# A change to a kernel

A Trainium2 kernel in Tile. Each change is traced through the code before it is run; then its result is given, and at the end why.

## The inputs

From the reference program:

~~~python
D_MODEL = 1024
BATCH = 1
SEQ = 256
DEPTH = 2
N_MEM = 256
MLSTM_HEADS = 4
MLSTM_HEAD_DIM = D_MODEL // 16
MLSTM_WIDTH = MLSTM_HEADS * MLSTM_HEAD_DIM
MLSTM_CHUNK = 64
MLSTM_CONV = 4
CONF_CHANNELS = D_MODEL // 4
CONF_KERNEL = 31
FOX_HEADS = 8
FOX_HEAD_DIM = D_MODEL // 16
FOX_WIDTH = FOX_HEADS * FOX_HEAD_DIM
FOX_BLOCK = 128
MIX_WIDTH = MLSTM_WIDTH + CONF_CHANNELS + FOX_WIDTH
XATTN_HEADS = 4
XATTN_HEAD_DIM = D_MODEL // 8
XATTN_WIDTH = XATTN_HEADS * XATTN_HEAD_DIM
D_FF = ((8 * D_MODEL // 3) + 255) // 256 * 256
N_EXPERTS = 8
TOP_K = 2
EXPERT_FF = D_FF
N_DENSE_LAYERS = (DEPTH + 1) // 2
N_MOE_LAYERS = DEPTH // 2
EPS = 1e-6
IN_SPLITS = (2 * MLSTM_WIDTH, MLSTM_WIDTH, MLSTM_WIDTH, MLSTM_HEADS, MLSTM_HEADS,
             2 * CONF_CHANNELS, FOX_WIDTH, FOX_WIDTH, FOX_WIDTH, FOX_HEADS)
IN_WIDTH = sum(IN_SPLITS)
IN_SPLIT_IDX = tuple(int(i) for i in np.cumsum(IN_SPLITS)[:-1])
kernel_name = "hybrid_mlstm_conformer_fox_moe_block"
~~~

The reference program's inputs, by name, type and shape:

~~~text
x: float32 [1, 256, 1024]
mem: float32 [1, 256, 1024]
norm_mix_w: float32 [2, 1024]
w_in: float32 [2, 1024, 3088]
mlstm_conv_w: float32 [2, 4, 512]
mlstm_conv_b: float32 [2, 512]
mlstm_b_i: float32 [2, 4]
mlstm_b_f: float32 [2, 4]
mlstm_norm_w: float32 [2, 256]
conf_conv_w: float32 [2, 31, 256]
conf_conv_b: float32 [2, 256]
conf_ln_w: float32 [2, 256]
conf_ln_b: float32 [2, 256]
fox_b_f: float32 [2, 8]
w_out: float32 [2, 1024, 1024]
norm_xattn_w: float32 [2, 1024]
norm_mem_w: float32 [2, 1024]
xattn_w_q: float32 [2, 1024, 512]
xattn_w_kv: float32 [2, 1024, 1024]
xattn_w_o: float32 [2, 512, 1024]
norm_ffn_w: float32 [2, 1024]
ffn_w_gate: float32 [1, 1024, 2816]
ffn_w_up: float32 [1, 1024, 2816]
ffn_w_down: float32 [1, 2816, 1024]
router_w: float32 [1, 1024, 8]
moe_w_gate: float32 [1, 8, 1024, 2816]
moe_w_up: float32 [1, 8, 1024, 2816]
moe_w_down: float32 [1, 8, 2816, 1024]
norm_final_w: float32 [1024]
~~~

## The kernel

This version passes the check below. Parts that the changes do not touch are left out, as marked.

~~~python
from contextlib import ExitStack, nullcontext
from itertools import chain, cycle, islice, repeat
import concourse.bass as bass
import concourse.tile as tile
from concourse import mybir
F32 = mybir.dt.float32
F32R = mybir.dt.float32r
BF16 = mybir.dt.bfloat16
I32 = mybir.dt.int32
AF = mybir.ActivationFunctionType
ALU = mybir.AluOpType
AX = mybir.AxisListType
PSUM = bass.MemoryType.PSUM
P = 128
T = 256
NT = T // P
D = 1024
KD = D // P
DEPTH = 2
FF = 2816
NFC = FF // 256
E = 8
EPS = 1e-6
NEG = -1e30
MAGIC = 1597463007.0
NSP = 132
NORMS = {"mix": 90, "xattn": 98, "mem": 106, "ffn": 114}
WOUT = (2, 3, 1, 0)
SEQ = ("ffmffcmf", "mcmmmcm")
# ... lines 30 to 36 stand in the diff
C = 64
NSHORT = 4
PLACES = (None, 0, 4, 1, 5, 2, 6, 3)
GROUPS = ((0,), (1, 2), (3, 4), (5, 6), (7,))
KEEP = 20
def run(gen):
    for _ in gen:
        pass
def order(pattern, **gens):
    for c in pattern:
        yield from islice(gens[c], 1)
class Norm:
    pass
class Halves:
    def __init__(self, *tiles):
        self.tiles = tiles
    def __getitem__(self, at):
        p, s = at
        h = s.start // 1024
        return self.tiles[h][p, s.start - h * 1024:s.stop - h * 1024]
class Trunk:
    def __init__(self, ctx, tc, a, out):
# ... lines 59 to 66 left out
    def weight_order(self):
        a, o = self.a, []
        rows = lambda w, j: w[j * 256:(j + 1) * 256, :].rearrange("(k p) n -> p k n", p=P)
        xk = lambda l, j: (("xk", l, j), a["xk"][l, j])
        for l in range(DEPTH):
# ... lines 72 to 80 left out
            o += [(("out", l, j), rows(a["w_out"][l], j)) for j in WOUT]
# ... lines 82 to 85 left out
            o += [(("xo", l, j), rows(a["xattn_w_o"][l], j)) for j in range(2)]
            if l == 0:
                o += [xk(l + 1, 0)]
            if l % 2 == 0:
                m = l // 2
                gu = [(("gu", l, fc, k), a["ffn_gu"][m, fc, k]) for fc in range(NFC) for k in range(2)]
                dn = [(("dn", l, fc), rows(a["ffn_w_down"][m], fc)) for fc in range(NFC)]
            else:
                m = l // 2
                gu = [(("gu", l, q * NFC + fc, k), self.expert_gu(m, q, fc, k))
                      for q in range(E) for fc in range(NFC) for k in range(2)]
                dn = [(("dn", l, q * NFC + fc), self.expert_dn(m, q, fc)) for q in range(E) for fc in range(NFC)]
# ... lines 98 to 106 left out
    def expert_gu(self, m, q, fc, hf):
        gu = self.a["moe_gu"]
        if q == 0:
            return gu[m, E - 1, fc, hf]
        return lambda: gu[m, bass.ds(self.ids[PLACES[q]], 1), fc, hf].rearrange("o p n -> p (o n)")
    def expert_dn(self, m, q, fc):
        dn = self.a["moe_w_down"]
        if q == 0:
            return dn[m, E - 1, fc * 256:(fc + 1) * 256, :].rearrange("(k p) n -> p k n", p=P)
        return lambda: dn[m, bass.ds(self.ids[PLACES[q]], 1), fc * 256:(fc + 1) * 256, :].rearrange(
            "o (k p) n -> p (o k) n", p=P)
    def load(self, src):
        src = src() if callable(src) else src
        slot = self.free.pop(0)
        st = slot()
        dst = st.rearrange("p (a b) -> p a b", b=src.shape[2]) if len(src.shape) == 3 else st
        self.fetched = self.nc.sync.dma_start(dst, src)
        return slot, st
    def halves(self, name):
        return Halves(*[next(self.pools[name]).tile([P, 1024], F32R, name=name) for _ in range(2)])
    def halve(self, slot, st):
# ... lines 128 to 136 left out
        self.free.append(slot)
        return wh, wl
    def spare(self):
        tile = self.big("wsp", F32, (P, 2048))
        self.free.append(lambda: tile)
        return self.free[-1]
    def stage(self):
        while self.free and self.nload < len(self.order):
            if self.free[0] is self.kept and self.nload >= len(self.order) - KEEP:
                self.free.pop(0)
# ... lines 147 to 160 left out
    def post(self, n, where, step):
        self.due.setdefault((self.now + n, where), []).append(step)
# ... lines 163 to 166 left out
    def high(self, i, q):
# ... lines 168 to 172 left out
        _, st, wh, _ = self.parts[i]
        s = slice(q * 1024, (q + 1) * 1024)
        self.nc.scalar.activation(wh[:, s], st[:, s], AF.Copy)
    def low(self, i, q):
        if i not in self.parts:
            return
        slot, st, wh, wl = self.parts[i]
# ... lines 180 to 182 left out
        if q == 1:
# ... lines 184 to 186 left out
            self.free.append(slot)
            self.stage()
    def slot(self, key, *products):
        t = self.nused
        assert self.order[t][0] == key, (self.order[t][0], key)
        self.now += 1
        if t + 1 < len(self.order) and t + 1 >= self.nsplit and t + 1 not in self.parts:
            self.high(t + 1, 0)
            self.high(t + 1, 1)
        self.places("act")
        self.high(t + 2, 0)
        self.low(t + 1, 0)
        self.places("dve mid", "act mid")
        self.high(t + 2, 1)
        self.low(t + 1, 1)
        w = self.ready.pop(key)
        products[0](*w)
        self.places("pe mid")
        products[1](*w)
        self.places("pe")
        self.nused += 1
    def rest(self):
        self.now += 1
        self.places("act", "dve mid", "act mid", "pe mid", "pe")
    def build(self):
# ... lines 212 to 220 stand in the diff
        self.sm = pool("sm", 4)
        self.t8 = pool("t8", 6)
        self.nr = pool("nr", 2)
        self.prm = const.tile([P, DEPTH, NSP], F32, name="prm")
        nc.sync.dma_start(self.prm, a["prm"].rearrange("l p n -> p l n"))
        x = self.x = const.tile([P, NT, D], F32, name="x")
        for i in range(NT):
            nc.sync.dma_start(x[:, i, :], a["x"][0, i * P:(i + 1) * P, :])
        self.onesb = const.tile([P, P], BF16, name="onesb")
        nc.gpsimd.memset(self.onesb, 1.0)
        self.warm(WARM[0])
        with tc.tile_pool(name="mid", bufs=1) as self.md, tc.tile_pool(name="wkb", bufs=2) as self.wb:
            with tc.tile_pool(name="tmp", bufs=1) as tmp:
                ii = tmp.tile([P, P], I32, name="ii")
                nc.gpsimd.iota(ii, pattern=[[1, P]], base=0, channel_multiplier=-1)
                jf = tmp.tile([P, P], F32, name="jf")
                nc.vector.tensor_copy(jf, ii)
                self.ident = const.tile([P, P], F32, name="ident")
                nc.vector.tensor_scalar(self.ident, jf, 0.0, None, op0=ALU.is_equal)
                self.identb = self.md.tile([P, P], BF16, name="identb")
                nc.vector.tensor_copy(self.identb, self.ident)
                self.mask_up = self.md.tile([P, P], BF16, name="mask_up")
# ... lines 243 to 263 left out
                self.slots = const.tile([P, P], BF16, name="slots")
                nc.vector.tensor_copy(self.slots, sl)
                ei = tmp.tile([P, E, E], I32, name="ei")
                nc.gpsimd.iota(ei, pattern=[[1, E], [-1, E]], base=0, channel_multiplier=0)
                ef = tmp.tile([P, E, E], F32, name="ef")
                nc.vector.tensor_copy(ef, ei)
                self.before = const.tile([P, E, E], F32, name="before")
                nc.vector.tensor_scalar(self.before, ef, 0.0, None, op0=ALU.is_gt)
            self.norm = self.begin("mix", 0)
            blocks = [(i, b) for i in range(NT) for b in range(2)]
            with tc.manual_schedule(engines={mybir.EngineType.Activation, mybir.EngineType.DVE}):
                square = lambda i, b: self.square(x[:, i, b * 512:(b + 1) * 512], self.norm.ss[:, i, b:b + 1])
                for q in blocks[:2]:
                    square(*q)
                for i, b in blocks:
                    self.turn(self.norm, x[:, i, :], i, b)
                self.warm(WARM[1])
                self.ahead(1)
                for q in blocks[2:]:
                    square(*q)
                self.diagonals(self.norm)
                self.ahead(2)
            for l in range(DEPTH):
                self.mixer(l)
                self.xattn(l)
# ... lines 289 to 296 stand in the diff
            self.xg = [self.big("xg", shape=(P, 2 * KD * P)) for _ in range(2)]
            self.spare()
            self.kept = self.spare()
            self.moe(0, 1)
    def warm(self, n):
        if n:
            ps = self.psum(name="wm")
            for _ in range(n):
                self.nc.tensor.matmul(ps[:, 0:P], self.onesb, self.onesb, start=True, stop=True)
    def paced(self):
        return self.tc.issue_after(self.mark.ins) if self.mark is not None else nullcontext()
    def urgent(self):
        return self.tc.high_priority(URGENT)
    def weave(self, main, fill, gap):
        main, fill = iter(main), iter(fill)
        while True:
            with self.urgent():
                if next(main, None) is None:
                    return
            t = 0.0
            while t < gap:
                c = next(fill, None)
                if c is None:
                    break
                t += c
    def psum(self, shape=(P, 512), name="ps"):
        return self.ps.tile(list(shape), F32, name=name, tag="ps")
    def big(self, name, dt=F32R, shape=(P, KD, T)):
        return self.t8.tile(list(shape), dt, name=name, tag="t8")
    def m4(self, name, shape):
        return self.md.tile(list(shape), F32, name=name, tag="m4", bufs=5)
    def m2(self, name, shape, dt=F32):
        return self.md.tile(list(shape), dt, name=name, tag="m2", bufs=6)
    def b2(self, name, shape, dt=F32):
        return self.wb.tile(list(shape), dt, name=name, tag="b2", bufs=6)
    def b1(self, name, shape, dt=F32):
        return self.wb.tile(list(shape), dt, name=name, tag="b1", bufs=6)
# ... lines 334 to 340 left out
    def split(self, hi, lo, src, scale=None):
        self.split_hi(hi, src, scale)
        self.split_lo(hi, lo, src, scale)
    def split_hi(self, hi, src, scale=1.0):
        return self.nc.scalar.activation(hi, src, AF.Copy, scale=1.0 if scale is None else scale)
    def split_lo(self, hi, lo, src, scale=None):
        if scale is None:
            self.nc.vector.tensor_tensor(lo, src, hi.bitcast(F32), op=ALU.subtract)
        else:
            self.nc.vector.scalar_tensor_tensor(lo, src, scale, hi.bitcast(F32), op0=ALU.mult, op1=ALU.subtract)
    def rsqrt(self, v, n, y=None):
        nc, sm = self.nc, self.sm
        if y is None:
# ... lines 354 to 358 left out
        for _ in range(3):
# ... lines 360 to 363 left out
    def square(self, src, ss):
        junk = self.nr.tile([P, 512], BF16, name="junk", bufs=1)
        self.nc.scalar.activation(junk, src, AF.Square, scale=1.0 / 32, accum_out=ss)
    def begin(self, name, l):
# ... lines 368 to 370 left out
        n.h = [self.big(f"hT{s}") for s in "hl"]
        n.ss = self.nr.tile([P, NT, 2], F32, name="ss")
        n.col = n.row = n.dg = None
        n.keep = self.md if name == "mem" else self.nr
        n.todo = []
        return n
    def turn(self, n, src, i, b):
        nc = self.nc
        ps = self.psum((P, 4, P), "hnt")
# ... lines 380 to 382 left out
        for k, o in enumerate(parts):
            self.turned = self.split_hi(n.h[0][o], ps[:, k, :], n.w[:, o[1]:o[1] + 1])
        for k, o in enumerate(parts):
            self.split_lo(n.h[0][o], n.h[1][o], ps[:, k, :], n.w[:, o[1]:o[1] + 1])
    def columns(self, n, col=None):
        if n.col is None:
            v = self.nr.tile([P, NT], F32, name="ssv")
            self.nc.vector.scalar_tensor_tensor(v, n.ss[:, :, 0], EPS, n.ss[:, :, 1], op0=ALU.add, op1=ALU.add)
            n.col = self.rsqrt(v, NT, n.keep.tile([P, NT], F32, name="ncol") if col is None else col)
        return n.col
    def diagonals(self, n):
        n.dg = [self.nr.tile([P, P], F32, name="ndg") for _ in range(NT)]
# ... lines 395 to 397 left out
    def rows(self, n):
        if n.row is None:
            ps = self.psum(name="nrow")
            n.row = n.keep.tile([P, T], F32, name="nrow")
            for i, dg in enumerate(n.dg or self.diagonals(n)):
                self.nc.tensor.matmul(ps[:, i * P:(i + 1) * P], self.ones, dg, start=True, stop=True)
            self.nc.scalar.activation(n.row, ps[:, 0:T], AF.Copy)
        return n.row
    def both(self, n):
        return self.rows(n)[:, None, :].to_broadcast([P, 2, T])
# ... lines 408 to 435 left out
    def scaled(self, n, dst, j, sc=None):
        def post(ps):
            o = dst[:, 2 * j:2 * j + 2, :]
            if sc is None:
                self.mark = self.nc.vector.tensor_tensor(o, ps, self.both(n), op=ALU.mult)
            else:
                self.mark = self.nc.vector.scalar_tensor_tensor(o, ps, sc, self.both(n), op0=ALU.mult, op1=ALU.mult)
        return post
# ... lines 444 to 447 left out
    def fm(self, key, hT, post):
        wh, wl = self.w(*key)
        ps = self.psum((P, 2, T), "fm")
# ... lines 451 to 457 left out
        post(ps)
    def tm(self, keys, hT, post):
        ps = [self.psum(name="tm") for _ in range(NT)]
        for hf in range(2):
            wh, wl = self.w(*keys[hf])
            for i in range(NT):
# ... lines 464 to 470 left out
                if hf == 1:
                    post(i, ps[i])
    def project(self, keys, chunks, cT, last, norm):
        ps = [[self.psum(name="pr") for _ in range(2)] for _ in range(NT)]
# ... lines 475 to 487 left out
        for j in range(nk - last):
# ... lines 489 to 491 left out
        ws = [self.w(*keys[j]) for j in range(nk - last, nk)]
        for i in range(NT):
            for j in range(nk - last, nk):
                yield from part(i, j, ws[j - nk + last])
    def residual(self, i, n, ps, norm):
        xs = self.x[:, i, n * 512:(n + 1) * 512]
        with self.urgent():
            self.nc.vector.tensor_tensor(xs, xs, ps, op=ALU.add)
        self.square(xs, norm.ss[:, i, n:n + 1])
        norm.todo.append(lambda: self.turn(norm, self.x[:, i, :], i, n))
    def gate_weights(self, l):
        gw = self.m2("gwp", (P, KD, 64))
        self.nc.sync.dma_start(gw, self.a["w_gate"][l])
        g = [self.m2(f"gw{s}", (P, KD, 64), F32R) for s in "hl"]
        with self.tc.issue_after(self.halved.ins):
            self.split_hi(g[0], gw)
        self.split_lo(g[0], g[1], gw)
        return g, self.prm[0:12, l, 122:124]
    def gate_rows(self, psg, gb):
        nc, md = self.nc, self.md
        zg = md.tile([64, T], F32, name="zg")
        nc.vector.tensor_tensor(zg, psg[0:64, 0:T], self.rows(self.norm)[0:64, :], op=ALU.mult)
# ... lines 514 to 519 left out
        nc.scalar.activation(self.sm.tile([1, 1], F32, name="tab", bufs=1), lf[0:1, 0:1], AF.Exp)
# ... lines 521 to 539 left out
    def gate_cols(self):
# ... lines 541 to 543 left out
        ps = self.psum(name="gc")
# ... lines 545 to 549 left out
    def attend(self, heads, scores, values, lead):
# ... lines 551 to 573 left out
        def turn(h):
            pe, n = st[h]
            pt = self.psum(name="pt")
# ... lines 577 to 592 left out
    def fox(self, cat, fq, fk, fv):
        nc = self.nc
        po, made = {}, {}
        def scores(h):
            if h % 2 == 0:
                pair(h)
            return made.pop(h), ((0, 128), (128, 384)), 1.0
        def pair(h):
            ps = [self.psum(name="fs") for _ in range(2)]
# ... lines 602 to 615 left out
            made[h], made[h + 1] = ps
        def values(h, pT):
            if h % 2 == 0:
                po[h // 2] = self.psum(name="po")
            o = po[h // 2][(h % 2) * 64:(h % 2) * 64 + 64, 0:256]
# ... lines 621 to 623 left out
            if h % 2:
                c = 4 + h // 2
                self.split(cat[0][:, c, :], cat[1][:, c, :], po.pop(h // 2)[:, 0:256])
# ... lines 627 to 639 left out
    def conf_norm(self, cat, hc, lw, lb):
        nc, sm = self.nc, self.sm
        pm = self.psum(name="lm")
# ... lines 643 to 649 left out
        pc = self.psum(name="lv")
# ... lines 651 to 657 left out
        dg = [self.b1("dg", (P, P)) for _ in range(NT)]
# ... lines 659 to 661 left out
        pr = self.psum(name="lr")
# ... lines 663 to 672 left out
    def mlstm(self, cat, qk, v1, so, nw):
        nc, sm = self.nc, self.sm
        psh = [self.psum(name="mh") for _ in range(NT)]
        pv = [p[:, 0:260].rearrange("p (h d) -> p h d", d=65) for p in psh]
        sws = {}
        for h in range(5):
            if h < 4:
                pw = self.psum(name="mw")
# ... lines 681 to 687 left out
                if h % 2 == 0:
                    made = [self.psum(name="ms") for _ in range(2)]
                    for s in range(NT):
                        for k in range(2):
                            r = slice(k * 64, k * 64 + 64)
                            o = made[k][:, 0:256] if s == 0 else made[k][:, 256:384]
                            nc.tensor.matmul(o, qk[r, 2 + h // 2, s * P:(s + 1) * P], qk[r, h // 2, s * P:T],
                                             start=True, stop=True)
                ps = made[h % 2]
# ... lines 697 to 725 left out
        for i in range(NT):
            ps = self.psum(name="mt")
# ... lines 728 to 730 left out
            for c, o in enumerate(parts):
                self.split_hi(cat[0][o], ps[:, c * P:(c + 1) * P], nw[:, c:c + 1])
            for c, o in enumerate(parts):
                self.split_lo(cat[0][o], cat[1][o], ps[:, c * P:(c + 1) * P], nw[:, c:c + 1])
        yield 1.0
    def mixer(self, l):
# ... lines 737 to 749 left out
        cat = [self.big(f"cat{s}") for s in "hl"]
# ... lines 751 to 753 left out
        def glu(j):
            def post(ps):
                ag = self.b2("ag", (P, 2, T))
                nc.vector.tensor_tensor(ag, ps, self.both(norm), op=ALU.mult)
                sg = self.b1("sg", (P, T))
                nc.scalar.activation(sg, ag[:, 1, :], AF.Tanh, scale=0.5)
                nc.vector.scalar_tensor_tensor(u[:, j, 30:], sg, 1.0, ag[:, 0, :], op0=ALU.add, op1=ALU.mult)
            return post
        def conv(j):
            def post(ps):
                for b in range(2):
                    c = 2 * j + b
                    pad = self.b1("pad", (P, 3 + T))
                    nc.gpsimd.memset(pad[:, 0:3], 0.0)
                    nc.vector.tensor_tensor(pad[:, 3:], ps[:, b, :], self.rows(norm), op=ALU.mult)
                    cv = self.b1("cv", (P, T))
                    nc.vector.tensor_scalar(cv, pad[:, 3:], mw[:, c, 3:4], mb[:, c:c + 1], op0=ALU.mult, op1=ALU.add)
                    for t in range(3):
                        nc.vector.scalar_tensor_tensor(cv, pad[:, t:t + T], mw[:, c, t:t + 1], cv,
                                                       op0=ALU.mult, op1=ALU.add)
                    th = self.b1("th", (P, T))
                    nc.scalar.activation(th, cv, AF.Tanh, scale=0.5)
                    nc.vector.scalar_tensor_tensor(qk[:, c, :], th, 1.0, cv, op0=ALU.add, op1=ALU.mult)
            return post
# ... lines 778 to 794 left out
        psg = self.psum(name="gates")
# ... lines 796 to 821 left out
        mid = self.xk(l, 0) if l == 0 else iter(())
        run(taps)
        norm = self.conf_norm(cat, hc, lw, lb)
        self.weave(order(SEQ[0], f=attn, m=heads, c=norm), mid, 0.8)
        run(mid)
        self.weave(order(SEQ[1], c=norm, m=heads), islice(wout, 16), 0.8)
        run(wout)
    def xattn(self, l):
# ... lines 830 to 839 left out
        ox = [self.big(f"ox{s}", shape=(P, 4, T)) for s in "hl"]
        def scores(h):
            ps = self.psum(name="xs")
# ... lines 843 to 846 left out
        def values(h, pT):
            po = self.psum(name="xo")
            v = pT.rearrange("p (i m t) -> p m i t", i=2, m=2)
            for m in range(2):
                nc.tensor.matmul(po[:, 0:T], vx[:, m, h * P:(h + 1) * P], v[:, m], start=m == 0, stop=m == 1)
            self.split(ox[0][:, h, :], ox[1][:, h, :], po[:, 0:T])
# ... lines 853 to 855 left out
        if l == DEPTH - 1:
            self.o = self.spare()().rearrange("p (i d) -> p i d", i=NT)
            self.spare()
# ... lines 859 to 867 left out
    def dense(self, j, l):
# ... lines 869 to 876 left out
        ps = [[self.psum(name="fd") for _ in range(2)] for _ in range(NT)]
        def down(fc, hh, hl):
            wh, wl = self.w("dn", l, fc)
            for i in range(NT):
                ts = slice(i * P, (i + 1) * P)
                for n in range(2):
                    for k in range(2):
                        fs = slice(k * 1024 + n * 512, k * 1024 + (n + 1) * 512)
                        self.mm3(ps[i][n], hh[:, k, ts], hl[:, k, ts], wh[:, fs], wl[:, fs],
                                 fc == 0 and k == 0, fc == NFC - 1 and k == 1)
                    if fc == NFC - 1:
# ... lines 888 to 890 left out
        for fc in range(NFC):
            hid = [self.b2(f"hid{s}", (P, 2, T), F32R) for s in "hl"]
            for k in range(2):
                def post(gu):
                    g = self.m2("g", (P, 2, T))
                    nc.vector.tensor_tensor(g, gu, self.both(norm), op=ALU.mult)
                    s = self.b1("fs", (P, T))
                    nc.scalar.activation(s, g[:, 0, :], AF.Silu)
                    nc.vector.tensor_tensor(s, s, g[:, 1, :], op=ALU.mult)
                    self.split(hid[0][:, k, :], hid[1][:, k, :], s)
                run(self.fm(("gu", l, fc, k), hT, post))
                if k == 0 and todo:
                    down(*todo.pop(0))
            todo.append((fc, *hid))
# ... lines 905 to 911 left out
    def route(self, hT, fill):
        nc, md = self.nc, self.md
        pl = self.psum((P, NT, 2, E), name="rt")
# ... lines 915 to 923 left out
        g1, g2 = [self.wb.tile([P, 256], F32, name="es")[:, 0:NT * E * E].rearrange("p (i e f) -> p i e f", i=NT, e=E)
                  for _ in range(2)]
# ... lines 926 to 937 left out
        pp = self.psum(name="rt")
# ... lines 939 to 947 left out
    def sort(self, pos, gates, pp):
# ... lines 949 to 952 left out
        space = lambda n: self.wb.tile([P, 256], F32, name="es")[:, 0:n * F * F]
# ... lines 954 to 984 left out
        nc.vector.scalar_tensor_tensor(mx, num[:, 1, NSHORT - 1:NSHORT], float(P - C), num[:, 1, F - 1:F],
                                       op0=ALU.add, op1=ALU.max)
        nc.vector.tensor_tensor(mx, mx, cnt[:, E - 1:E], op=ALU.max)
        mxi = md.tile([P, 1], I32, name="mxi")
        nc.vector.tensor_copy(mxi, mx)
        self.ids = [nc.values_load(ids[0:1, r:r + 1], engines=[mybir.EngineType.SP], min_val=0, max_val=F - 1)
                    for r in range(F)]
        return *out, cap, mxi
    def moe(self, j, l):
        tc, nc, a, md, wb, sm = self.tc, self.nc, self.a, self.md, self.wb, self.sm
        hm = [md.tile([P, NT, D], F32R, name=f"hm{s}") for s in "hl"]
        norm = self.norm
        twice = md.tile([P, 2, C], BF16, name="twice")
        eye = md.tile([P, C], F32, name="eye")
        xs = md.tile([P, 2 * KD * C], F32R, name="xs")
        def halves(i, n):
            s = slice(n * 512, (n + 1) * 512)
            self.split(hm[0][:, i, s], hm[1][:, i, s], self.x[:, i, s])
        with tc.manual_schedule(engines={mybir.EngineType.DVE}), self.urgent():
            self.flush(norm)
            halves(0, 0)
# ... lines 1006 to 1011 stand in the diff
        def gather(lists, xg):
            oh = lists[0][0]
            lo = C if lists[0][1] else 0
            w = len(lists) * P - lo
            ohs = oh.rearrange("p i n s -> p i (n s)")
            xg = [t.rearrange("p (k s t) -> p k s t", s=2, t=C) if short else t.rearrange("p (s k t) -> p k s t", s=2, t=P)
                  for t, (_, short) in zip(xg, lists)]
            xr = wb.tile([P, len(lists)], F32, name=f"xr{len(lists)}")
            at = [slice(m * P + (C if short else 0), (m + 1) * P) for m, (_, short) in enumerate(lists)]
            ps = {}
            def products(k):
                ps[k] = self.psum(name="xg")
                for s in range(2):
                    for i in range(NT):
                        nc.tensor.matmul(ps[k][:, lo:lo + w], hm[1 - s][:, i, k * P:(k + 1) * P], ohs[:, i, lo:lo + w],
                                         start=s == 0 and i == 0, stop=s == 1 and i == NT - 1)
            def highs(k):
                for t, c in zip(xg, at):
                    self.split_hi(t[:, k, 0], ps[k][:, c], norm.w[:, k:k + 1])
            def lows(k):
                for t, c in zip(xg, at):
                    self.split_lo(t[:, k, 0], t[:, k, 1], ps[k][:, c], norm.w[:, k:k + 1])
            def scales():
                ps["r"] = self.psum(name="xr")
                for m in range(len(lists)):
                    for i in range(NT):
                        nc.tensor.matmul(ps["r"][:, m:m + 1], oh[:, i, m, :].bitcast(F32), rms[:, i:i + 1],
# ... lines 1039 to 1041 left out
            def steps():
                for k in range(KD):
                    products(k)
# ... lines 1045 to 1049 left out
            def spread(n):
                for k in range(KD):
                    self.post(n + k, "pe", lambda k=k: products(k))
                    self.post(n + k + 1, "act mid", lambda k=k: highs(k))
                    self.post(n + k + 2, "dve mid", lambda k=k: lows(k))
                self.post(n + KD, "pe", scales)
                self.post(n + KD + 1, "dve mid", keep_scales)
            return xg, xr, steps, spread
        turns, downs, adds = [], [], []
        def behind():
            for q in (turns, downs, adds):
                if q:
                    q.pop(0)()
        def drain():
            while turns or downs or adds:
                behind()
        def later(step):
            downs.append(step)
            if len(downs) == 1:
                downs.insert(0, lambda: None)
        def evacuate(ps, oh, gate):
            y = []
# ... lines 1072 to 1082 stand in the diff
            for i in range(NT):
                adds.append(lambda i=i: scatter(i, oT, y, gate))
        def scatter(i, oT, y, gate):
            ts = slice(i * P, (i + 1) * P)
            for n in range(2):
                pz = self.psum(name="ez")
                nc.tensor.matmul(pz, oT[:, ts], y[n][1], start=True, stop=False)
                nc.tensor.matmul(pz, oT[:, ts], y[n][0], start=False, stop=True)
                xs = self.x[:, i, n * 512:(n + 1) * 512]
                nc.vector.scalar_tensor_tensor(xs, pz, gate(i), xs, op0=ALU.mult, op1=ALU.add)
        def expert(gu, dn, x, xr, oh, gate):
            ps = [self.psum(name="ed") for _ in range(2)]
            def turn(fc, s):
                pt = self.psum((P, 2, P), "et")
                for k in range(2):
                    nc.tensor.transpose(pt[:, k, :], s[:, k * P:(k + 1) * P], self.ident)
                hh = wb.tile([P, 2, P], F32R, name="ehh", bufs=3)
                hl = wb.tile([P, 2, P], F32R, name="ehl", bufs=3)
                self.split(hh, hl, pt)
                later(lambda: down(fc, hh, hl))
            def down(fc, hh, hl):
                wh, wl = dn(fc)
                for n in range(2):
                    for k in range(2):
                        fs = slice(k * 1024 + n * 512, k * 1024 + (n + 1) * 512)
                        self.mm3(ps[n], hh[:, k, :], hl[:, k, :], wh[:, fs], wl[:, fs],
                                 fc == 0 and k == 0, fc == NFC - 1 and k == 1)
                if fc == NFC - 1:
                    evacuate(ps, oh, gate)
            for fc in range(NFC):
                pg = self.psum(name="eg")
                for hf in range(2):
                    wh, wl = gu(fc, hf)
                    for k in range(4):
                        c = hf * 4 + k
                        fs = slice(k * 512, (k + 1) * 512)
                        self.mm3(pg, x[:, c, 0], x[:, c, 1], wh[:, fs], wl[:, fs], c == 0, c == KD - 1)
                s = wb.tile([P, 256], F32, name="es")
                nc.scalar.activation(s, pg[:, 0:256], AF.Silu, scale=xr)
# ... lines 1122 to 1128 stand in the diff
                fs = slice(k * 512, (k + 1) * 512)
                self.mm3(pg, x[:, c, 0], x[:, c, 1], wh[:, fs], wl[:, fs], c == 0, c == KD - 1)
            def chain(pg):
                s = wb.tile([P, 256], F32, name="es")
                h = [wb.tile([P, 2, P], F32R, name=f"eh{p}", bufs=3) for p in "hl"]
                pt = self.psum((P, 2, P), "et")
                def turn():
                    for k in range(2):
                        nc.tensor.transpose(pt[:, k, :], s[:, k * P:(k + 1) * P], self.ident)
                self.post(1, "act", lambda: nc.scalar.activation(s, pg[:, 0:256], AF.Silu, scale=xr))
                self.post(1, "dve mid", lambda: nc.vector.scalar_tensor_tensor(
                    s, pg[:, 256:512], xr, s, op0=ALU.mult, op1=ALU.mult))
                self.post(1, "pe", turn)
                self.post(2, "act", lambda: self.split_hi(h[0], pt))
                self.post(2, "dve mid", lambda: self.split_lo(*h, pt))
                return h
            def down(ps, h, n, k, start, stop, wh, wl):
                fs = slice(k * 1024 + n * 512, k * 1024 + (n + 1) * 512)
                self.mm3(ps[n], h[0][:, k, :], h[1][:, k, :], wh[:, fs], wl[:, fs], start, stop)
            return part, chain, down
        def short(x, xr):
            both = x.rearrange("p k s t -> p k (s t)")
            comb = wb.tile([P, C], F32, name="comb")
            nc.vector.tensor_scalar(comb, eye, xr, None, op0=ALU.mult)
            def part(pg, hf, k, wh, wl):
                c = hf * 4 + k
                fs = slice(k * 512, (k + 1) * 512)
                for w in (wl, wh):
                    nc.tensor.matmul(pg, both[:, c], w[:, fs], start=c == 0 and w is wl, stop=c == KD - 1 and w is wh)
            def chain(pg):
                g = wb.tile([P, 512], F32, name="eg", bufs=1)
                s = wb.tile([P, 256], F32, name="es")[:, 0:2 * C].rearrange("p (k t) -> p k t", t=C)
                h = wb.tile([P, 2, P], F32R, name="ehh", bufs=3)
                hs = h.rearrange("p k (s t) -> p k s t", t=C)
                pt = self.psum((P, 4, C), "et")
                def turn():
                    for b in range(4):
                        nc.tensor.matmul(pt[:, b, :], g[:, b * P:(b + 1) * P], comb, start=True, stop=True)
                self.post(1, "act", lambda: nc.scalar.activation(g, pg, AF.Copy))
                self.post(1, "pe mid", turn)
                self.post(2, "act", lambda: nc.scalar.activation(s, pt[:, 0:2, :], AF.Silu))
                self.post(2, "dve mid", lambda: nc.vector.tensor_tensor(s, s, pt[:, 2:4, :], op=ALU.mult))
                self.post(2, "act mid", lambda: self.split_hi(hs[:, :, 0, :], s))
                self.post(3, "dve mid", lambda: self.split_lo(hs[:, :, 0, :], hs[:, :, 1, :], s))
                return h
            def down(ps, h, n, k, start, stop, wh, wl):
                fs = slice(k * 1024 + n * 512, k * 1024 + (n + 1) * 512)
# ... lines 1176 to 1207 stand in the diff
                    self.slot(("gu", l, q * NFC + fc, hf), *[
                        lambda wh, wl, k=k: [part(pg, hf, j, wh, wl) for j in (k, k + 1)] for k in (0, 2)])
                h = chain(pg)
                def downs(fc=fc, h=h):
                    steps = [lambda wh, wl, n=n: [
                        down(ps, h, n, k, fc == 0 and k == 0, fc == NFC - 1 and k == 1, wh, wl) for k in range(2)]
# ... lines 1214 to 1221 stand in the diff
        groups = {}
        def lists_of(n):
            places = GROUPS[n]
            oh = wb.tile([P, NT, len(places), P], F32R, name="oh")
            which = [(oh, q % 2 == 1) for q in places]
            def mark(i, m, q):
                p = pos[:, i, E - 1:E] if q == 0 else by[0][:, i, PLACES[q]:PLACES[q] + 1]
                src = twice.rearrange("p s t -> p (s t)") if which[m][1] else self.slots
                return nc.vector.tensor_scalar(oh[:, i, m, :], src, p, None, op0=ALU.is_equal)
            marks = [lambda i=i, m=m, q=q: mark(i, m, q) for i in range(NT) for m, q in enumerate(places)]
            xg, xr, steps, spread = gather(which, [self.xg[q // 2 % 2] if q % 2 == 0 else xs for q in places])
            groups[n] = oh, xg, xr
            return marks, steps, spread
        def prepare():
            marks, steps, _ = lists_of(0)
            for m in marks:
                self.hold = m()
            return steps()
        def spread(n):
            marks, _, rest = lists_of(n)
            for i, m in enumerate(marks):
                self.post(1 + i, "dve mid", m)
            rest(1 + len(marks))
# ... lines 1245 to 1250 left out
        gates = md.tile([P, NT, E], F32, name="gates")
        nc.vector.tensor_tensor(nm, nm, rms, op=ALU.mult)
        for i in range(NT):
            nc.scalar.activation(gates[:, i, :], lg[:, i, :], AF.Exp, bias=nm[:, i:i + 1], scale=rms[:, i:i + 1])
        nc.vector.tensor_tensor(gates, gates, sel, op=ALU.mult)
        su = md.tile([P, NT], F32, name="esum")
        nc.vector.tensor_reduce(su, gates, axis=AX.X, op=ALU.add)
        nc.vector.reciprocal(su, su)
        nc.vector.tensor_tensor(gates, gates, su[:, :, None].to_broadcast([P, NT, E]), op=ALU.mult)
        *by, cap, mxi = self.sort(pos, gates, pp)
        nc.vector.tensor_copy(twice, self.slots[:, None, 0:C].to_broadcast([P, 2, C]))
        nc.vector.tensor_tensor(eye, self.ident[:, 0:C], self.ident[:, C:P], op=ALU.add)
        longest = nc.values_load(mxi[0:1, 0:1], min_val=0, max_val=T + P - C)
        with tc.manual_schedule(engines={mybir.EngineType.PE, mybir.EngineType.Activation, mybir.EngineType.DVE}):
            for n, places in enumerate(GROUPS):
                oh, xg, xr = groups.pop(n)
                for m, q in enumerate(places):
                    def at(fc):
                        if q == E - 1 and fc == NFC - 6:
                            self.final_weights()
                        if m == len(places) - 1 and fc == 2 and n + 1 < len(GROUPS):
# ... lines 1272 to 1281 stand in the diff
        cnt = md.tile([P, 1], F32, name="no")
        nc.vector.memset(cnt, 1.0)
        fetch = lambda src: self.halve(*self.load(src))
        gus, dns = a["moe_gu"], a["moe_w_down"]
        with tc.If(longest > P):
            with tc.For_i(0, E, 1) as ev:
                pick = sm.tile([P, E], F32, name="pick", bufs=1)
                nc.vector.tensor_scalar(pick, self.slots[:, 0:E], cnt[:, 0:1], None, op0=ALU.is_equal)
                nc.vector.tensor_scalar(cnt, cnt, 1.0, None, op0=ALU.add)
                col = sm.tile([P, 2, NT], F32, name="col", bufs=1)
                tmp = sm.tile([P, NT, E], F32, name="ptmp", bufs=1)
                for s, src in enumerate((pos, gates)):
                    nc.vector.tensor_tensor(tmp, src, pick[:, None, :].to_broadcast([P, NT, E]), op=ALU.mult)
                    nc.vector.tensor_reduce(col[:, s, :], tmp, axis=AX.X, op=ALU.add)
                off = sm.tile([P, 1], F32, name="off", bufs=1)
                nc.vector.tensor_tensor(pick, pick, cap, op=ALU.mult)
                nc.vector.tensor_reduce(off, pick, axis=AX.X, op=ALU.add)
                nc.vector.tensor_scalar(col[:, 0, :], col[:, 0, :], off, None, op0=ALU.subtract)
                oh = wb.tile([P, NT, 1, P], F32R, name="oh1", tag="oh")
                for i in range(NT):
                    nc.vector.tensor_scalar(oh[:, i, 0, :], self.slots, col[:, 0, i:i + 1], None, op0=ALU.is_equal)
                (xg,), xr, steps, _ = gather([(oh, False)], [self.xg[1]])
                run(steps())
                expert(lambda fc, hf: fetch(gus[j, bass.ds(ev, 1), fc, hf].rearrange("o p n -> p (o n)")),
                       lambda fc: fetch(dns[j, bass.ds(ev, 1), fc * 256:(fc + 1) * 256, :].rearrange(
                           "o (k p) n -> p (o k) n", p=P)),
                       xg, xr, oh[:, :, 0, :], lambda i: col[:, 1, i:i + 1])
                drain()
            self.final()
    def final_weights(self):
        nc = self.nc
        assert self.kept not in self.free
        self.wf = self.kept()[:, 0:D]
        ps = [self.psum((P, 4, P), "wf") for b in range(2)]
# ... lines 1316 to 1319 left out
        for k in range(8):
            b = k // 4
            self.post(1 + k, "dve mid", lambda k=k: diagonal(k))
            self.post(1 + k, "pe", lambda k=k: nc.tensor.matmul(ps[k // 4][:, k % 4, :], self.ones, dg[k], start=True, stop=True))
        for b in range(2):
            self.post(5 + 4 * b, "act", lambda b=b: nc.scalar.activation(
# ... lines 1326 to 1340 left out
def trunk(tc, a, out):
    with ExitStack() as ctx:
        Trunk(ctx, tc, a, out)
def pack(inputs):
# ... lines 1345 to 1349 left out
    def fm(m):
        L, _, n = m.shape
        return np.ascontiguousarray(m.reshape(L, KD, P, n // 256, 2, P).transpose(0, 3, 2, 4, 1, 5)).reshape(
            L, n // 256, P, 2 * KD * P)
    def tm(m):
        L = m.shape[0]
# ... lines 1356 to 1359 left out
    def chan(m):
        L = m.shape[0]
# ... lines 1362 to 1401 left out
~~~

## The check

Each version is built for the chip and then run in the instruction-level simulator with its race detector on. The run must end, and the outputs must be finite and agree with the reference within bounds. A version can fail by a data race, a semaphore race, a deadlock, NaN or inf, wrong values, a read of memory that it has not written, or a refusal by the build. The simulator fills memory that was never written with NaN and refuses most reads of bytes that still belong to an earlier tile. Tile gives a tile its slot at its first write; tiles of one tag take their slots in the order in which the code first writes them, while other ready work may be reordered; a deadlock over slots is found when the kernel is built.

## Change 1, to the kernel above

~~~diff
--- before.py
+++ after.py
@@ -30,7 +30,7 @@
 TAPS = (4, 2)
 LEAD = 1
 CUT = (512, 1024)
-STAGES = (4, 1)
+STAGES = 4
 HALVES = (5, {"wh": 2, "wl": 1})
 WARM = (40, 72)
 URGENT = 500
@@ -212,9 +212,9 @@
         tc, nc, ctx, a = self.tc, self.nc, self.ctx, self.a
         pool = lambda name, bufs, **k: ctx.enter_context(tc.tile_pool(name=name, bufs=bufs, **k))
         const = self.const = pool("const", 1)
-        self.wst = pool("wst", STAGES[0])
+        self.wst = pool("wst", STAGES)
         slot = lambda p: lambda: p.tile([P, 2048], F32, name="wst")
-        self.free = [slot(self.wst)] * STAGES[0]
+        self.free = [slot(self.wst)] * STAGES
         self.wp = pool("wp", HALVES[0])
         self.pools = {n: repeat(self.wp) for n in ("wh", "wl")}
         self.ps = pool("ps", 8, space=PSUM)
@@ -289,8 +289,7 @@
                 if l % 2 == 0:
                     self.dense(l // 2, l)
         with tc.tile_pool(name="emid", bufs=1) as self.md, tc.tile_pool(name="ewkb", bufs=2) as self.wb, \
-                tc.tile_pool(name="wst2", bufs=STAGES[1]) as wst2, ExitStack() as more:
-            self.free += [slot(wst2)] * STAGES[1]
+                ExitStack() as more:
             for n, k in HALVES[1].items():
                 p = more.enter_context(tc.tile_pool(name=f"{n}2", bufs=k))
                 self.pools[n] = cycle([self.wp] * HALVES[0] + [p] * k)
@@ -1006,6 +1005,8 @@
             halves(0, 1)
             halves(1, 0)
             lg, pos, sel, pp = self.route(norm.h, lambda: halves(1, 1))
+        for _ in range(2):
+            self.spare()
         self.split_ahead = 2
         self.cut = CUT[1]
         rms = norm.keep.tile([P, NT], F32, name="ncol")
@@ -1072,11 +1073,11 @@
             po = self.psum(name="eo")
             for i in range(NT):
                 nc.tensor.transpose(po[:, i * P:(i + 1) * P], oh[:, i, :].bitcast(F32), self.ident)
-            oT = wb.tile([P, T], F32R, name="oT", bufs=1)
+            oT = wb.tile([P, T], F32R, name="oT")
             nc.vector.tensor_copy(oT, po[:, 0:T])
             for n in range(2):
-                yh = wb.tile([P, 512], F32R, name="yh")
-                yl = wb.tile([P, 512], F32R, name="yl")
+                yh = wb.tile([P, 512], F32R, name="yh", bufs=4)
+                yl = wb.tile([P, 512], F32R, name="yl", bufs=4)
                 self.split(yh, yl, ps[n])
                 y.append((yh, yl))
             adds.append(lambda: None)
@@ -1122,7 +1123,7 @@
                 nc.vector.scalar_tensor_tensor(s, pg[:, 256:512], xr, s, op0=ALU.mult, op1=ALU.mult)
                 behind()
                 turns.append(lambda fc=fc, s=s: turn(fc, s))
-        pending = []
+        pending, made = [], {}
         def long(x, xr):
             def part(pg, hf, k, wh, wl):
                 c = hf * 4 + k
@@ -1176,32 +1177,56 @@
                 for w in (wl, wh):
                     nc.tensor.matmul(ps[n], h[:, k], w[:, fs], start=start and w is wl, stop=stop and w is wh)
             return part, chain, down
-        def leave(ps, oh, gate):
-            y = [[wb.tile([P, 512], F32R, name=f"y{p}") for p in "hl"] for _ in range(2)]
+        def enter(oh, gate):
             po = self.psum(name="eo")
-            oT = wb.tile([P, T], F32R, name="oT", bufs=1)
+            oT = wb.tile([P, T], F32R, name="oT")
+            gs = wb.tile([P, 1], F32, name="gs", bufs=3)
             def rows():
                 for i in range(NT):
                     nc.tensor.transpose(po[:, i * P:(i + 1) * P], oh[:, i, :].bitcast(F32), self.ident)
-            def scatter(pz, i, n):
+                for i in range(NT):
+                    nc.tensor.matmul(po[:, T:T + 1], oh[:, i, :].bitcast(F32), gate(i), start=i == 0, stop=i == NT - 1)
+            def keep():
+                nc.vector.tensor_copy(oT, po[:, 0:T])
+                nc.vector.tensor_copy(gs, po[:, T:T + 1])
+            self.post(1, "pe", rows)
+            self.post(2, "dve mid", keep)
+            return oT, gs
+        def leave(ps, oT, gs):
+            y = [[wb.tile([P, 512], F32R, name=f"y{p}", bufs=4) for p in "hl"] for _ in range(2)]
+            for n in range(2):
+                self.post(1 + n, "act", lambda n=n: self.split_hi(y[n][0], ps[n], gs))
+                self.post(1 + n, "dve mid", lambda n=n: self.split_lo(*y[n], ps[n], gs))
+            return oT, y
+        def back(made, last):
+            pz = {(i, n): self.psum(name="ez") for n in range(2) for i in range(NT)} if last else {}
+            def products(i, n, m):
+                oT, y = made[m]
                 for v in y[n][::-1]:
-                    nc.tensor.matmul(pz, oT[:, i * P:(i + 1) * P], v, start=v is y[n][1], stop=v is y[n][0])
-            def add(pz, i, n):
+                    nc.tensor.matmul(pz[i, n], oT[:, i * P:(i + 1) * P], v, start=m == 0 and v is y[n][1],
+                                     stop=m == 1 and v is y[n][0])
+            def scatter(i, n):
+                if not last:
+                    pz[i, n] = self.psum(name="ez")
+                    products(i, n, 0)
+                products(i, n, 1)
+            def add(i, n):
                 xs = self.x[:, i, n * 512:(n + 1) * 512]
-                nc.vector.scalar_tensor_tensor(xs, pz, gate(i), xs, op0=ALU.mult, op1=ALU.add)
-            rows()
-            for n in range(2):
-                self.post(1 + n, "act", lambda n=n: self.split_hi(y[n][0], ps[n]))
-                self.post(1 + n, "dve mid", lambda n=n: self.split_lo(*y[n], ps[n]))
-            self.post(1, "dve mid", lambda: nc.vector.tensor_copy(oT, po[:, 0:T]))
-            for n in range(2):
-                for i in range(NT):
-                    pz = self.psum(name="ez")
-                    self.post(2 + 2 * n + i, "pe", lambda pz=pz, i=i, n=n: scatter(pz, i, n))
-                    self.post(3 + 2 * n + i, "dve mid", lambda pz=pz, i=i, n=n: add(pz, i, n))
+                nc.vector.tensor_tensor(xs, xs, pz[i, n], op=ALU.add)
+            def follow():
+                for n in range(2):
+                    for i in range(NT):
+                        self.post(2 + 2 * n + i, "pe", lambda i=i, n=n: scatter(i, n))
+                        self.post(3 + 2 * n + i, "dve mid", lambda i=i, n=n: add(i, n))
+            if last:
+                for n in range(2):
+                    for i in range(NT):
+                        products(i, n, 0)
+            return follow
         def expert_slots(q, kind, x, xr, oh, gate, at):
             ps = [self.psum(name="ed") for _ in range(2)]
             part, chain, down = kind(x, xr)
+            way = None
             for fc in range(NFC):
                 pg = self.psum(name="eg")
                 for hf in range(2):
@@ -1214,8 +1239,12 @@
                         for n in range(2)]
                     self.slot(("dn", l, q * NFC + fc), *steps)
                     if fc == NFC - 1:
-                        leave(ps, oh, gate)
+                        made[q % 2] = leave(ps, *way)
+                        if q % 2 and q < E - 1:
+                            back(made, False)()
                 at(fc)
+                if fc == 2:
+                    way = enter(oh, gate)
                 if pending:
                     pending.pop(0)()
                 pending.append(downs)
@@ -1272,10 +1301,12 @@
                             spread(n + 1)
                     gate = lambda i, q=q: gates[:, i, E - 1:E] if q == 0 else by[1][:, i, PLACES[q]:PLACES[q] + 1]
                     expert_slots(q, short if q % 2 else long, xg[m], xr[:, m:m + 1], oh[:, :, m, :], gate, at)
-            for _ in range(2):
-                self.rest()
+            self.rest()
+            follow = back(made, True)
+            self.rest()
             for step in pending:
                 step()
+            follow()
             while self.due:
                 self.rest()
         self.final()
~~~

### Trace

1. Hunks in order.
 - `STAGES = 4`: pool `wst` keeps 4 buffers; the opening of the free list is the same length.
 - `wst2` (1 buffer of [P, 2048] F32) and its `self.free +=` go away.
 - `moe`: two more `self.spare()` calls after `route`, each a `big("wsp")` tile of tag `t8`, appended to `self.free`.
 - `evacuate`: `oT` goes from 1 to the pool's 2 buffers, `yh`/`yl` from 2 to 4.
 - `made = {}` added beside `pending`.
 - `leave` split into `enter` (po, oT, new `gs`), `leave` (y scaled by `gs`) and `back` (two experts accumulate in one `ez` bank).
 - `expert_slots`: `enter` at fc 2, `back` after odd experts.
 - Tail: one rest, `back(made, True)`, one rest, pending, `follow()`.

2. Is `gs` right? In `enter` the column `po[:, T:T+1]` gets `oh[:, i, :].bitcast(F32)` as stationary [128, 128] and `gate(i)` as moving [128, 1], i = 0 with start, i = 1 accumulating. The start clears the bits of the whole bank, not its data, as the Trainium skill's PSUM page states, and the two transposes before it are already complete results of 256 columns. Column 256 lies within the 512 of the bank. For short experts `twice` marks slots s and s + 64, so both rows get the same gate, and the scatter sums both. An empty slot gets 0. The arithmetic closes.

3. Are the operands legal? `split_hi(y, ps, gs)` passes a [P, 1] scale to ACTIVATE, and `split_lo` passes it as the scalar of `scalar_tensor_tensor` with one PSUM tensor input. `add` has one PSUM input. All engines that touch PSUM here are PE, ACT and DVE. Legal.

4. Does `gs` or `oT` exist before it is read, and not get overwritten early? Take the slot in which `downs` of fc 10 of q = 1 runs, inside fc 0 of q = 2, as 0. `leave` posts y[0] at 1 and y[1] at 2; `follow` posts scatters at "pe" of 2, 3, 4, 5 and adds at "dve mid" of 3 to 6. y[0] precedes slot 2 and y[1] precedes slot 4. fc 1 takes slots 1 to 3, fc 2's gate/up slots are 4 and 5, so `enter` for q = 2 posts rows at 6 and `keep` at 7. The last read of oT 0 and 1 is at 5, so two `oT` buffers suffice. Four `yh` and four `yl` hold one pair; the next y comes about 33 slots later. `way` is local to each call, so the late `downs` closure finds its own. Closed.

5. Does the pair in `made` match? q even stores `made[0]`, and q odd stores `made[1]` and calls `back(made, False)()` for 1, 3, 5. For q = 7 the tail opens four banks with `products(i, n, 0)` from q = 6, then runs `downs`, which stores `made[1]`, then `follow()` posts `products(i, n, 1)`. The flags are start only on m = 0 low and stop only on m = 1 high. Each `pz[i, n]` is its own bank, so no other group clears its bits. Closed.

6. Does PSUM run out of its 8 buffers? Around fc 2 with a spread: `ed` 2, `eg` 1, `et` 1, `eo` 1, `xg` 2, which is 7 even if all were live at once. In the tail: `ed` 2 and `ez` 4, after `et` was read at the first rest, which is 6. The two `wf` banks were posted at fc 5, with their last printed read posted at +9, and 16 slots follow. Closed.

7. Is the tail long enough for the last short chain? It posts up to +3; the slot of `downs` 9 is +1 and the two rests are +2 and +3. Still enough.

8. Now the two new spares. `spare` reads `tile = self.big("wsp", F32, (P, 2048))` and `self.free.append(lambda: tile)`. `big` takes tag `t8`, and `self.t8 = pool("t8", 6)` is unchanged. Which `t8` tiles stay in use through the expert loop? In `xattn` of the last layer: `self.o = self.spare()()...` (1) and `self.spare()` (2). In `build`: two `xg` (3, 4), `self.spare()` (5), `self.kept = self.spare()` (6). That exactly fills 6 and fits the passing code: ox and the ffn norm's hT h and l hold two slots each before they die, and `xg` is first written after `route` by `gather`. The new pair makes 8.

9. Might some of the eight be dead when the others need a slot? A spare is one tile, handed out again and again: `load` does `self.free.pop(0)` and `slot()`, and `low` appends the same slot again after use. Of the spares, the printed lines drop only `kept`, and only at `self.nload >= len(self.order) - KEEP`, the last 20 loads, after which it still serves as `self.wf`. The expert layer has 8 × 33 = 264 loads, so each of the six spares is written, read and rewritten throughout. `xg[0]` serves q = 0 and 4; `xg[1]` serves q = 2 and 6 and again the `If` block. A tile is released only after its last accessor, so none of the eight is released in the first experts. The removed `wst2` buffer came from another pool and frees no `t8` slot; `norm.h`, dead after `route`, gives up two slots that the passing version already uses.

10. Does the build actually reach the seventh first write? Four slots belong to o, the spare, spare 5 and `kept`; two remain for `xg[0]`, `xg[1]` and the two new spares. The free list is first in, first out, and the ring is 10 long against 33 loads per expert, so both new spares come up in the first expert's loads at the latest. `xg[0]` is first written by `prepare`, and `xg[1]` by `highs` of `spread(1)`, posted at fc 2 of q = 0. Whichever two come first, the third finds no slot.
 - If it is a spare's load, the split of its weight waits for it in manual order on ACT and DVE, with later expert work behind it; that work still reads and rewrites the older spares, so they cannot be released before it.
 - If it is `xg[1]`'s first write, ACT is in manual order, so it stops there; the release needs later expert work behind it on ACT and the loads that work frees.
 Both are cycles.

11. Space: `wst2` gives back 8192 bytes; `yh`, `yl` and `oT` add 4096 + 4096 + 1024 = 9216, plus three small `gs`. The growth is small and the total cannot be formed, as tiles of some pools are left out. Lines 147 to 160 of `stage` are left out too; nothing printed there makes a slot vanish in mid-layer.

12. Weighing: the new pairing of experts, its flags, timing and PSUM use close. The `t8` count does not: eight long-lived tiles against six buffers, on every schedule, so a slot wait that nothing ends is expected when the kernel is built. A space refusal is only a remote possibility. The forecast is a deadlock over slots.

Verdict before the run: it deadlocks (chance of passing: 8 in 100).

### Result

The version deadlocked.

~~~text
DeadlockException: Deadlock detected!
Tile wsp_6777 (needed by I-6999, InstDMACopy from kernel.py::123) is waiting for a slot of tag 't8' of pool 't8' (bufs=6); all of that tag's slots are held by wsp_6480, wsp_6481, wsp_6690, wsp_6691, wsp_6776, xg_6688.
Tile wst_7299 (needed by I-7300, InstDMACopy from kernel.py::123) is waiting for a slot of tag 'wst' (without tag= or offset=, a tile's tag is its name) of pool 'wst' (bufs=4); all of that tag's slots are held by wst_7026, wst_7107, wst_7134, wst_7156.
If the tiles on a line above must be live at the same time, raise bufs= for their tag or give some of them another tag.
  line 1429, in kernel: with tile.TileContext(nc) as tc:
~~~

## Trying a fix

Steps 8 to 10 found it: wsp_6777 is the second new spare; wsp_6776, four older spares and xg_6688 hold t8's six slots, and xg_6689 still needs one. The wst line is the same stall downstream. Dropping both new spares suits; bufs=8 would add 16384 bytes per partition.

~~~diff
--- before.py
+++ after.py
@@ -1006,6 +1006,4 @@
             halves(1, 0)
             lg, pos, sel, pp = self.route(norm.h, lambda: halves(1, 1))
-        for _ in range(2):
-            self.spare()
         self.split_ahead = 2
         self.cut = CUT[1]
~~~

Six long-lived t8 tiles then meet six buffers, as in the passing kernel. The staging ring is 8, one below its former 9; from the last 20 loads to fc 5 of q = 7 about 13 loads pass, so kept is still dropped before its assert. Pairing, gs and the four y buffers stay. Space grows by roughly 1.1 KiB over the passing kernel, and the deadlock may have hidden a refusal or a fault in the pairing. A pass is likely. Chance of passing: 77 in 100.

The patched version passed the check.

The pass confirms that six long-lived `t8` tiles fit six buffers; the patched version was not run on a chip. The patch cures the deadlock and gives up both added spares, so the ring is 8, not the change's 10. No run tested `enter` or `back` alone. The name `xg_6689` is inferred from numbering, not printed by the message; the "about 13 loads" and calling the `wst` line "downstream" rest partly on left-out lines of `stage`.

## Why change 1 failed

The rule comes from the message: tiles of one tag that are live together need that many `bufs`. Before the change, `self.t8 = pool("t8", 6)` covered exactly four spares and the two `xg`; the fifth extra stage came from `wst2`, a pool of its own. The repair restores that count of six.

On a chip. The build stops while the instructions are being ordered, so no program exists and nothing reaches a chip.

The trace in hindsight. The forecast was right. Steps 8 to 10 decided it, and their count holds.

Step 10 left open which tile would be third; the message answers it: the second new spare's load, with the other new spare and one `xg` among the holders. Its account of why older spares stay held is inferred from the code and agrees with the holders listed.

Step 11 could not form the space total; the patched version builds, which settles it for that version. Its pass also shows no fault in the expert pairing, `gs` and PSUM counts of steps 2 to 7 under this check. Steps 9 and 11 reason beside left-out lines of `stage`; step 11 says so, and step 9 limits itself to the printed lines.

To carry over. When a change adds long-lived tiles to a shared tag, count against `bufs` the tiles of that tag that must hold slots at the same time, including a tile whose first write comes while the others are still in use. A tile that a free list hands out again holds its slot until the last instruction that reads or writes it is done.
